# A change to a kernel

A Trainium2 kernel in raw Bass. Each change is traced through the code before it is run; then its result is given, and at the end why.

## The inputs

From the reference program:

~~~python
D_MODEL = 2048
BATCH = 1
SEQ = 128
DEPTH = 1
DEC_BATCH = 1
DEC_SEQ = 512
PAST_LEN = 128
GRID_W = 64
RW_HEADS = 16
RW_HEAD = 64
RW_DIM = RW_HEADS * RW_HEAD
DECAY_LORA = 64
AAA_LORA = 64
GATE_LORA = 128
RW_LN_EPS = 64e-5
HG_HEADS = 8
HG_DK = 128
HG_DV = 128
HG_KDIM = HG_HEADS * HG_DK
HG_VDIM = HG_HEADS * HG_DV
HG_CHUNK = 32
N_EXPERTS = 16
EXPERT_FF = 1024
CAPACITY_FACTOR = 2
NORM_EPS = 1e-6
N_MOD = 6
RW_COLS = 3 * RW_DIM + 2 * DECAY_LORA + 2 * AAA_LORA + GATE_LORA
HG_COLS = 3 * HG_KDIM + 2 * HG_VDIM
GATE_COLS = 2 * D_MODEL
IN_COLS = RW_COLS + HG_COLS + GATE_COLS
kernel_name = 'hybrid_rwkv7_hgrn2_ecmoe_diffusion_step'
_drawn_inputs = setup_inputs
def setup_inputs(seed: int = 0) -> dict:
    key = jax.random.key(seed)
    ks = iter(jax.random.split(key, 32))
    nrm = lambda shape, scale: jax.random.normal(next(ks), shape, jnp.float32) * scale
    uni = lambda shape, lo, hi: jax.random.uniform(next(ks), shape, jnp.float32, lo, hi)
    D = D_MODEL
    return {
        'x_prompt': nrm((BATCH, SEQ, D), 1.0),
        'x_sample': nrm((DEC_BATCH, DEC_SEQ, D), 1.0),
        'c': nrm((DEC_BATCH, D), 1.0),
        'state_rwkv': nrm((DEC_BATCH, DEPTH, 2, RW_HEADS, RW_HEAD, RW_HEAD), 0.5),
        'state_hgrn': nrm((DEC_BATCH, DEPTH, 2, HG_HEADS, HG_DK, HG_DV), 0.5),
        'c_ctx': nrm((D,), 1.0),
        'norm1_g': 1.0 + nrm((DEPTH, D), 0.02),
        'norm2_g': 1.0 + nrm((DEPTH, D), 0.02),
        'final_norm_g': 1.0 + nrm((D,), 0.02),
        'ada_w': nrm((DEPTH, D, N_MOD * D), D ** -0.5),
        'ada_b': nrm((DEPTH, N_MOD * D), 0.02),
        'w_in': nrm((DEPTH, D, IN_COLS), D ** -0.5),
        'rw_mu': uni((DEPTH, 2, RW_COLS), 0.0, 0.5),
        'rw_w0': uni((DEPTH, 2, RW_DIM), -5.0, 1.0),
        'rw_w2': nrm((DEPTH, 2, DECAY_LORA, RW_DIM), 0.5 * DECAY_LORA ** -0.5),
        'rw_a0': nrm((DEPTH, 2, RW_DIM), 0.5),
        'rw_a2': nrm((DEPTH, 2, AAA_LORA, RW_DIM), 0.5 * AAA_LORA ** -0.5),
        'rw_g2': nrm((DEPTH, GATE_LORA, RW_DIM), GATE_LORA ** -0.5),
        'rw_k_k': 0.85 + nrm((DEPTH, RW_DIM), 0.05),
        'rw_k_a': 1.0 + nrm((DEPTH, RW_DIM), 0.05),
        'rw_r_k': nrm((DEPTH, RW_HEADS, RW_HEAD), 0.1),
        'rw_ln_w': 1.0 + nrm((DEPTH, RW_DIM), 0.05),
        'rw_ln_b': nrm((DEPTH, RW_DIM), 0.02),
        'hg_lb': nrm((DEPTH + 1, 2, HG_KDIM), 1.0),
        'hg_norm_g': 1.0 + nrm((DEPTH, HG_VDIM), 0.02),
        'w_br_rwkv': nrm((DEPTH, RW_DIM, D), RW_DIM ** -0.5),
        'w_br_hgrn': nrm((DEPTH, HG_VDIM, D), HG_VDIM ** -0.5),
        'w_out': nrm((DEPTH, D, D), D ** -0.5),
        'moe_router': nrm((DEPTH, D, N_EXPERTS), D ** -0.5),
        'moe_w_gate': nrm((DEPTH, N_EXPERTS, D, EXPERT_FF), D ** -0.5),
        'moe_w_up': nrm((DEPTH, N_EXPERTS, D, EXPERT_FF), D ** -0.5),
        'moe_w_down': nrm((DEPTH, N_EXPERTS, EXPERT_FF, D), EXPERT_FF ** -0.5),
    }
def setup_inputs(seed=0):
    import zlib
    import numpy as np
    out = dict(_drawn_inputs(seed))
    spreads = {}
    factors = {'state_rwkv': 16.63,
     'state_hgrn': 8.0,
     'norm1_g': 2.673,
     'norm2_g': 3.02,
     'final_norm_g': 8.193,
     'rw_ln_w': 3.312,
     'rw_ln_b': 17.669,
     'hg_norm_g': 5.307}
    for name, (base, spread) in spreads.items():
        noise = np.random.default_rng([zlib.crc32(name.encode()), seed]).standard_normal(out[name].shape)
        drawn = base * np.exp(spread * noise) if base else spread * noise
        out[name] = jnp.asarray(drawn.astype(out[name].dtype))
    for name, factor in factors.items():
        out[name] = (out[name] * factor).astype(out[name].dtype)
    return out
~~~

## The kernel

This version passes the check below. Parts that the changes do not touch are left out, as marked.

~~~python
from contextlib import ExitStack, contextmanager
import math
import concourse.bass as bass
from concourse import mybir
P = 128
D = 2048
KT = D // P
NS, NP = 512, 128
T = NS + NP
TT = T // P
GRID_W = 64
RW_HEADS, RW_DIM = 16, 1024
PAIRS = RW_HEADS // 2
L = 64
NCH = T // L
BL = L // 2
HG_HEADS = 8
# ... lines 18 to 22 left out
CAP_S, CAP_P = 2 * NS // NE, 2 * NP // NE
# ... lines 24 to 37 left out
    before = nc.snapshot_sems()
# ... lines 39 to 46 left out
def stage_modulation(nc, I, S):
    with ExitStack() as ctx:
        sb = lambda name, shape, dt=F32: ctx.enter_context(nc.sbuf_tensor(name, shape, dt))
        sg = lambda name: nc.alloc_semaphore("ad_" + name)
        RING, KH, BANKS = 4, KT // 2, 3
# ... lines 52 to 61 left out
        ps = ctx.enter_context(nc.psum_tensor("psA", [P, 8, 512], F32))
# ... lines 63 to 68 left out
        block = ctx.enter_context(nc.Block())
        @block.sync
        def _(sp):
# ... lines 72 to 104 left out
            for i in range(3):
                c = 3 * RW_DIM + i * P
                sp.dma_start(S["slots"][i][:, :, :], I["w_in"][0].rearrange("(k p) n -> p k n", p=P)[:, :, c:c + P])\
                    .then_inc(S["wlora_in"], 16)
        @block.gpsimd
        def _(pool):
# ... lines 111 to 132 left out
            pool.sem_inc(s_const, 1)
# ... lines 134 to 199 left out
        def _(dve):
# ... lines 201 to 219 left out
            for i in range(4):
# ... lines 221 to 227 left out
                dve.sem_inc(s_modT, 1)
                link(nc.vector.scalar_tensor_tensor(out=A1[:, js, :], in0=modT[:, KT + 4 * i:KT + 4 * i + 4, :], scalar=1.0,
                                                    in1=bcast(ptab[:, 2, G1 + 4 * i:G1 + 4 * i + 4], 2, 2), op0=ALU.add, op1=ALU.mult))
                for j in range(4 * i, 4 * i + 4):
                    dve.wait_ge(s_xT, j + 1)
                    b = 4 + 2 * (j % 2)
                    nc.vector.tensor_scalar(S["hT"][:, j, 0:NS], ps[:, b, :], A1[:, j, 0:1], modT[:, j, 0:1],
                                            ALU.mult, ALU.add).then_inc(s_h, 1)
                    nc.vector.tensor_scalar(S["hT"][:, j, NS:T], ps[:, b + 1, 0:NP], A1[:, j, 1:2], modT[:, j, 1:2],
# ... lines 237 to 239 left out
HALF = T // 2
# ... lines 241 to 280 left out
def mix_neighbours(nc, link, out, raw, c, mu0, mu1):
    link(nc.vector.tensor_scalar(out, raw, c, None, ALU.mult))
    for cut, w in ((slice(0, NS), GRID_W), (slice(NS, T), NP)):
# ... lines 284 to 294 left out
def stage_lora(nc, I, S):
    with ExitStack() as ctx:
        sb = lambda name, shape, dt=F32: ctx.enter_context(nc.sbuf_tensor(name, shape, dt))
        sg = lambda name: nc.alloc_semaphore(name)
        w = S["slots"]
        raw = S["raw"]
        cl = sb("clora", [P, 3])
        ps = ctx.enter_context(nc.psum_tensor("psL", [P, 8, 512], F32))
        s_p, s_raw, s_v, s_mix, s_th = map(sg, (
            "lora_projected", "lora_raw", "lora_vec", "lora_mixed", "lora_tanh"))
        block = ctx.enter_context(nc.Block())
# ... lines 306 to 332 left out
        def _(dve):
# ... lines 334 to 345 left out
            dve.sem_inc(s_mix, 1)
            dve.wait_ge(s_th, 2)
            link(nc.vector.tensor_scalar(lora[:, 2, :], lora[:, 2, :], 0.5, 0.5, ALU.mult, ALU.add))
def stage_rwkv(nc, I, O, S):
    with ExitStack() as ctx:
        sb = lambda name, shape, dt=F32: ctx.enter_context(nc.sbuf_tensor(name, shape, dt))
# ... lines 352 to 357 left out
        SLOTS = 3
        w = S["slots"]
        raw, mix = S["raw"], sb("mix", [P, 3, T])
        kk, kds, ysum, outr = (sb(n, [P, T]) for n in ("kk", "kds", "ysum", "outr"))
        t1, t2, t3, t4, t5 = (sb(f"t{i}", [P, T]) for i in range(1, 6))
        lor = sb("lorasum", [P, 2, 2, T])
        gate = [sb(f"gate{i}", [P, T]) for i in range(2)]
# ... lines 365 to 382 left out
        ps = ctx.enter_context(nc.psum_tensor("psR", [P, 8, 512], F32))
        block = ctx.enter_context(nc.Block())
# ... lines 385 to 398 left out
        def tile_source(n):
            if n < 3:
                return n * RW_DIM
            r, i = divmod(n - 3, 7)
            if i < 4:
                return GATE0 + (4 * r + i) * P
            return HG0 + (i - 4) * HG_DIM if r == PAIRS - 1 else (i - 4) * RW_DIM + (r + 1) * P
        TILES = 3 + 7 * PAIRS
# ... lines 407 to 418 left out
        def _(sp):
            win = I["w_in"][0].rearrange("(k p) n -> p k n", p=P)
            for n in range(3, TILES):
                sp.wait_ge(sem("tile_done"), n - SLOTS + 1)
                c = tile_source(n)
                sp.dma_start(w[n % SLOTS][:, :, :], win[:, :, c:c + P]).then_inc(S["rw_in"][n % SLOTS], 16)
                if n >= 8 and (n - 8) % 7 == 0 and (n - 8) // 7 + 1 < PAIRS:
# ... lines 426 to 430 left out
            for i in (2, 0, 1):
                n = TILES + (i - TILES) % SLOTS
                sp.wait_ge(sem("tile_done"), n - SLOTS + 1)
# ... lines 434 to 436 left out
        def _(pool):
            for r in range(PAIRS):
# ... lines 439 to 466 left out
            for i in range(2):
                pool.wait_ge(sem(f"gate_out{i}"), 16 * 2 * PAIRS)
            pool.wait_ge(sem("final_out"), 32 * PAIRS)
            pool.wait_ge(sem("outr_out"), 16 * PAIRS)
        @block.tensor
        def _(pe):
            W = lambda name, n: pe.wait_ge(sem(name), n)
            done = [0]
            def fill(count):
                for p in range(done[0], min(done[0] + count, TILES * TILE)):
                    n, i = divmod(p, TILE)
                    h, k = divmod(i, KT)
                    if i == 0:
                        pe.wait_ge(S["rw_in"][n % SLOTS], 16 * (n // SLOTS + 1))
                        if n >= 2:
                            W("tile_taken", n - 1)
                    mm = nc.tensor.matmul(ps[:, 2 * (n % 2) + h, 0:HALF], w[n % SLOTS][:, k, :], S["hT"][:, k, h * HALF:(h + 1) * HALF],
# ... lines 484 to 487 left out
            def sums(lhsT, rhs, b):
# ... lines 489 to 542 left out
            def inverse(r):
# ... lines 544 to 550 left out
                for i in range(LEV):
                    for d in both:
                        for k, (c0, n) in enumerate(HALVES):
# ... lines 554 to 558 left out
                            for c in range(c0, c0 + n):
                                o = cols(4 + q % 4, n, 3 * BL)[:, c - c0, :]
                                if i == 0:
# ... lines 562 to 565 left out
                                    continue
# ... lines 567 to 599 left out
            def through_inverse(r):
# ... lines 601 to 605 left out
                W("tile_taken", min(first_gate(r) + 5, TILES))
# ... lines 607 to 658 left out
            for r in range(PAIRS):
# ... lines 660 to 675 left out
                sums(blockones, t3[:, :], 4).then_inc(sem("kk_sums"), 1)
# ... lines 677 to 696 left out
                sums(blockones, t1[:, :], 4).then_inc(sem("bonus_sums"), 1)
                sums(blockones, ysum[:, :], 6).then_inc(sem("mean_sums"), 1)
                fill(8)
                W("bonus_ready", r + 1)
                sums(g2[r % 2][:, 2, :], lora[:, 2, :], 4).then_inc(sem("gate_sums"), 1)
                W("y_centred", r + 1)
                W("y_squares", r + 1)
                sums(blockones, t2[:, :], 6).then_inc(sem("var_sums"), 1)
                fill(first_gate(r + 1) * TILE - done[0])
        @block.scalar
        def _(act):
# ... lines 708 to 722 left out
            for r in range(PAIRS):
# ... lines 724 to 733 left out
                A(Vn[0][:, :, :].rearrange("p c l -> p (c l)"), ps[:, 6:8, :].rearrange("p a n -> p (a n)")[:, 0:T], ACT.Copy).then_inc(sem("v_taken"), 1)
# ... lines 735 to 784 left out
                A(ysum[:, :], ps[:, 6:8, :].rearrange("p a n -> p (a n)")[:, 0:T], ACT.Copy).then_inc(sem("y_taken"), 1)
# ... lines 786 to 792 left out
        def _(dve):
# ... lines 794 to 803 left out
            for r in range(PAIRS):
                link(V.tensor_copy(pp[:, :], S["ptab"][:, 1, 0:120].rearrange("p (n e) -> p n e", e=PAIRS)[:, :, r]))
# ... lines 806 to 810 left out
                for i in range(3):
                    W("tile_taken", i + 1 if r == 0 else first_gate(r) - 3 + i + 1)
                    mix_neighbours(nc, link, mix[:, i, :], raw[:, i, :], dp[:, i:i + 1], pp[:, i:i + 1], pp[:, 3 + i:4 + i])
                    dve.sem_inc(sem("mixed"), 1)
# ... lines 815 to 848 left out
                dve.sem_inc(sem("raw_free"), 1)
# ... lines 850 to 913 left out
                for d in both:
# ... lines 915 to 919 left out
                    dve.sem_inc(sem("final_taken"), 1)
# ... lines 921 to 931 left out
                W("gate_sums", r + 1)
                if r:
                    W("outr_out", 16 * r)
                did(V.tensor_tensor(as_halves(outr[:, :]), as_halves(t4[:, :]), half_view(ps, 4), ALU.mult), "round_done", r + 1)
HLEV = (1, 2, 4, 8, 16, 32, 64)
HKINDS = 5
HB = 32
def stage_hgrn(nc, I, O, S):
    with ExitStack() as ctx:
        sb = lambda name, shape, dt=F32: ctx.enter_context(nc.sbuf_tensor(name, shape, dt))
        C = S["consts"]
        sems = {}
        def sem(name):
            if name not in sems:
                sems[name] = nc.alloc_semaphore("hg_" + name)
            return sems[name]
        w = S["slots"] + [sb(f"whg{i}", [P, KT, P]) for i in range(3, HKINDS)]
        halfraw = sb("halfraw", [P, 3, T])
        th = sb("hth", [P, 4, T])
        vT, gh = halfraw[:, 1, :], halfraw[:, 2, :]
        q, sgate = sb("hq", [P, T]), sb("sgate", [P, T])
        both = range(2)
        key, incl, excl = ([sb(f"{n}{d}", [P, T]) for d in both] for n in ("key", "incl", "excl"))
        qs, ks = ([sb(f"{n}{d}", [P, T]) for d in both] for n in ("qs", "ks"))
        att = sb("att", [P, TT, P])
        near = sb("attnear", [P, TT, HB])
        kn = [sb(f"kn{d}", [P, TT, P]) for d in both]
        vn = sb("vn", [P, TT, P])
        st = [sb(f"hst{d}", [P, TT - 1, P]) for d in both]
        fin = sb("hfin", [P, 2, P])
        o1, rt, osq = (S["raw"][:, i, :] for i in range(3))
        HAVE = 3
        w_in = S["hg_in"] + [sem(f"w_in{i}") for i in range(3, HKINDS)]
        lbp = sb("lbp", [P, 3, 16])
        NL = len(HLEV)
        NEAR = 1 + sum(1 for m in HLEV if 2 * m <= HB)
# ... lines 968 to 974 stand in the diff
        TILES = HG_HEADS * HKINDS
        def tok(b, c):
            return ps[:, b + c // 4, (c % 4) * P:(c % 4 + 1) * P]
        def seg(ap, m, half):
            return ap.rearrange("p (j a r) -> p j a r", a=2, r=m)[:, :, half, :]
        grams = lambda r, g: (NL + 1) * r + g + 1
        gram_bank = lambda g: 6 - 2 * (g % 2)
        def blocks_of(g):
            m = HLEV[g - 1] if g else 1
            if 2 * m <= HB:
                return HB, [(s, s) for s in quarter]
            w = m
            parts = [slice(w * i, w * i + w) for i in range(P // w)]
            return w, [(s, parts[i ^ 1]) for i, s in enumerate(parts)]
        @block.sync
        def _(sp):
            win = I["w_in"][0].rearrange("(k p) n -> p k n", p=P)
            s0 = lambda d: I["state_hgrn"][0, 0, d].rearrange("h k v -> (h k) v")
            s1 = lambda d: O["new_state_hgrn"][0, 0, d].rearrange("h k v -> (h k) v")
            def load(n):
                r, i = divmod(n, HKINDS)
                if r:
                    sp.wait_ge(sem("projected"), n - HKINDS + 1)
                c = HG0 + i * HG_DIM + r * P
                sp.dma_start(w[i][:, :, :], win[:, :, c:c + P]).then_inc(w_in[i], 16)
            for n in range(3, HKINDS):
                load(n)
            sp.dma_start(S["br"][:, 0], S["outr"].rearrange("n p t -> p n t")).then_inc(S["outr_in"], 16)
            for n in range(HKINDS + HAVE, 2 * HKINDS):
                load(n)
            for r in range(HG_HEADS):
                ahead = r + 2 < HG_HEADS
                if r:
                    sp.wait_ge(sem("states_used"), r)
                for d, c in ((0, 0), (1, TT - 2)):
                    sp.dma_start(st[d][:, c, :], s0(d)[r * P:(r + 1) * P, :]).then_inc(sem("s0_in"), 16)
# ... lines 1011 to 1018 left out
                if r == HG_HEADS - 2:
                    sp.wait_ge(sem("projected"), TILES)
                    merge_weights(sp, I, S, 0)
                    merge_weights(sp, I, S, 1)
            sp.wait_ge(sem("fin_out"), 32 * HG_HEADS)
        @block.gpsimd
        def _(pool):
# ... lines 1026 to 1030 left out
            link(nc.gpsimd.memset(hm[:, :, :], 0.0))
            link(nc.gpsimd.tensor_copy(hm[:, 0, :], C["ident"][:, :]))
            for l, m in enumerate(HLEV[:NEAR - 1]):
                nj = P // (2 * m)
                for d in both:
                    v = seg(hm[:, 1 + l, :], m, 1 - d)
                    link(nc.gpsimd.memset(v, 1.0))
                    link(nc.gpsimd.affine_select(out=v, in_=v, compare_op=ALU.is_ge, fill=0.0, base=-m * d,
                                                 pattern=[[-2 * m, nj], [0, m]], channel_multiplier=1))
                    link(nc.gpsimd.affine_select(out=v, in_=v, compare_op=ALU.is_ge, fill=0.0, base=m - 1 + m * d,
                                                 pattern=[[2 * m, nj], [0, m]], channel_multiplier=-1))
            for s in quarter:
                link(nc.gpsimd.tensor_copy(hn[s, :, :], hm[s, :, s]))
            pool.sem_inc(sem("masks_made"), 1)
            for r in range(HG_HEADS):
                pool.wait_ge(sem("att_taken"), (NL + 1) * r + NEAR)
                if r:
                    pool.wait_ge(sem("o_sums"), r)
                for s in quarter:
                    nc.gpsimd.tensor_copy(att[s, :, s], near[s, :, :]).then_inc(sem("near_placed"), 1)
        @block.tensor
        def _(pe):
            W = lambda name, n: pe.wait_ge(sem(name), n)
            ident = C["ident"][:, :]
            done = [HAVE * TILE]
            def fill(count):
                for p in range(done[0], min(done[0] + count, TILES * TILE)):
                    n, k2 = divmod(p, TILE)
                    h, k = divmod(k2, KT)
                    r, i = divmod(n, HKINDS)
                    b = 2 * (n % 2)
                    if k2 == 0:
                        pe.wait_ge(w_in[i], 16 * (r if i < HAVE else r + 1))
                        if n >= 2:
                            W("raw_taken", n - 1)
                    mm = nc.tensor.matmul(ps[:, b + h, 0:HALF], w[i][:, k, :], S["hT"][:, k, h * HALF:(h + 1) * HALF],
                                          start=(k == 0), stop=(k == KT - 1))
# ... lines 1068 to 1073 stand in the diff
                    for s, t in pairs:
                        mm = nc.tensor.matmul(ps[s, gram_bank(g), c * w:(c + 1) * w], k[:, c * P + s.start:c * P + s.stop],
                                              q[:, c * P + t.start:c * P + t.stop], start=True, stop=True)
                return mm
            pe.sem_inc(sem("projected"), HAVE)
            fill((HKINDS - HAVE) * TILE)
            for r in range(HG_HEADS):
                W("raw_taken", HKINDS * r + 4)
                if r:
                    W("o_scaled", r)
                for c in range(TT):
                    mm = nc.tensor.transpose(tok(4, c), vT[:, c * P:(c + 1) * P], ident)
                mm.then_inc(sem("v_turned"), 1)
                fill(18)
                W("diag_ready", r + 1)
                gram(0, qs[1], q).then_inc(sem("grams"), 1)
                W("vn_ready", r + 1)
                for l in range(NL):
                    W("scaled", 4 * (NL * r + l + 1))
                    if l:
# ... lines 1094 to 1099 stand in the diff
                        W("att_taken", (NL + 1) * (r + 1))
                    for c in range(TT):
                        mm = nc.tensor.transpose(tok(4 + 2 * d, c), ks[d][:, c * P:(c + 1) * P], ident)
                    mm.then_inc(sem("k_turned"), 1)
                fill(8)
                for d in both:
                    W("kn_ready", 2 * r + d + 1)
                    for c in range(TT):
# ... lines 1108 to 1113 stand in the diff
                    mm = nc.tensor.matmul(tok(4, c), vn[:, c, :], att[:, c, :], start=True, stop=(c == TT - 1))
                    if c < TT - 1:
                        for d in both:
# ... lines 1117 to 1122 stand in the diff
                mm.then_inc(sem("norm_sums"), 1)
                fill(min((r + 2) * HKINDS * TILE, TILES * TILE) - done[0])
        @block.scalar
        def _(act):
            W = lambda name, n: act.wait_ge(sem(name), n)
            A = nc.scalar.activation
            W("lb_diff", 1)
            A(lbp[:, 0, :], lbp[:, 0, :], ACT.Tanh, scale=0.5).then_inc(sem("lb_tanh"), 1)
            def take_raw(r, kinds):
                for i in kinds:
                    n = HKINDS * r + i
                    if n >= HAVE:
                        W("projected", n + 1)
                    if r:
                        W("raw_free", r)
                    src = half_view(ps, 2 * (n % 2)) if n >= HAVE else as_halves(S["raw"][:, i, :])
                    raw = {0: (0, 0.5), 3: (1, 1.0), 4: (2, 0.5)}.get(i)
                    tan = {0: 0, 1: 1, 2: 2, 4: 3}.get(i)
                    if tan is not None:
                        t = A(as_halves(th[:, tan, :]), src, ACT.Tanh, scale=0.5)
                    if raw is not None:
                        t = A(as_halves(halfraw[:, raw[0], :]), src, ACT.Copy, scale=raw[1])
                    t.then_inc(sem("raw_taken"), 1)
            take_raw(0, range(HKINDS))
            for r in range(HG_HEADS):
                last = r == HG_HEADS - 1
                W("v_turned", r + 1)
                A(vn[:, :, :].rearrange("p a b -> p (a b)"), wide(4), ACT.Copy).then_inc(sem("vn_ready"), 1)
                if not last:
                    take_raw(r + 1, range(3))
                for d in both:
                    W("k_turned", 2 * r + d + 1)
                    A(kn[d][:, :, :].rearrange("p a b -> p (a b)"), wide(4 + 2 * d), ACT.Copy).then_inc(sem("kn_ready"), 1)
                if not last:
                    take_raw(r + 1, (3,))
                W("o_sums", r + 1)
                A(osq[:, :], wide(4), ACT.Square).then_inc(sem("o_squares"), 1)
# ... lines 1160 to 1164 left out
        def _(dve):
# ... lines 1166 to 1184 left out
            for r in range(HG_HEADS):
                W("raw_taken", HKINDS * (r + 1))
# ... lines 1187 to 1200 left out
                dve.sem_inc(sem("raw_free"), 1)
# ... lines 1202 to 1208 left out
                def grow(l):
                    m = HLEV[l]
                    wide_t = lambda a: a.broadcast_to([P, T // (2 * m), m])
# ... lines 1212 to 1220 left out
                def take(g):
                    W("grams", grams(r, g))
                    w, pairs = blocks_of(g)
                    sums = ps[:, gram_bank(g), 0:TT * w].rearrange("p (c t) -> p c t", t=w)
                    if g < NEAR:
                        did(V.copy_predicated(near[:, :, :], i32(bcast(hn[:, g, :], TT, 1)), sums), "att_taken", grams(r, g))
                        return
                    for s, t in pairs:
                        ins = V.tensor_copy(att[s, :, t], sums[s])
                    did(ins, "att_taken", grams(r, g))
                scale(0)
                W("scaled", 4 * NL * r + 4)
                grow(0)
                if r:
                    W("near_placed", 4 * r)
                take(0)
                for l in range(NL):
                    if l + 1 < NL:
                        scale(l + 1)
                        W("scaled", 4 * (NL * r + l + 2))
                        grow(l + 1)
                    take(l + 1)
                for d in both:
                    V.tensor_tensor(ks[d][:, :], key[d][:, :], excl[d][:, :], ALU.mult).then_inc(sem("state_factors"), 1)
                    V.tensor_tensor(qs[d][:, :], q[:, :], incl[d][:, :], ALU.mult).then_inc(sem("state_factors"), 1)
                W("state_factors", 4 * (r + 1))
                W("s0_in", 32 * (r + 1))
                if r:
                    W("fin_out", 32 * r)
                for d in both:
                    W("kv_sums", 2 * r + d + 1)
                    did(V.tensor_copy(fin[:, d, :], tok(4 + 2 * d, TT - 1)), "fin_ready", 2 * r + d + 1)
                for j in range(TT - 2):
                    for d in both:
                        c, c2 = (j, j + 1) if d == 0 else (TT - 2 - j, TT - 3 - j)
                        e = c * P + (P - 1 if d == 0 else 0)
                        step(V.scalar_tensor_tensor(out=st[d][:, c2, :], in0=st[d][:, c, :], scalar=incl[d][:, e:e + 1],
                                                    in1=tok(4 + 2 * d, c), op0=ALU.mult, op1=ALU.add))
                    W("vector_line", line[0])
                dve.sem_inc(sem("states_ready"), 1)
                W("norm_root", r + 1)
                dve.sem_inc(sem("states_used"), 1)
                link(V.reciprocal(rt[:, :], rt[:, :]))
                did(V.tensor_tensor(o1[:, :], wide(4), rt[:, :], ALU.mult), "o_scaled", r + 1)
                did(V.scalar_tensor_tensor(out=S["br"][:, 1, r, :], in0=o1[:, :], scalar=S["ptab"][:, 2, HGN + r:HGN + r + 1], in1=sgate[:, :],
                                           op0=ALU.mult, op1=ALU.mult), "round_done", r + 1)
def merge_weights(sp, I, S, j):
# ... lines 1268 to 1273 stand in the diff
        sg = lambda name: ctx.enter_context(nc.semaphore("mg_" + name))
        SLOTS, RING, KQ = 2, 5, 4
        w, br = S["slots"], S["br"]
        th = [sb(f"gth{s}", [P, 2, T]) for s in range(SLOTS)]
        m1, m2 = (S["slots"][2][:, 5 * i:5 * i + 5, :].rearrange("p k n -> p (k n)") for i in range(2))
        spare = S["spare"]
        part = [spare[:, 512 * i:512 * i + 512] for i in range(2)]
        piece = [S["hT"][:, :, :].rearrange("p k t -> p (k t)")[:, i * 2048:(i + 1) * 2048].rearrange("p (k n) -> p k n", k=KQ)
                 for i in range(RING)]
        wideb = [spare[:, 1024:1536], S["slots"][2][:, 10:14, :].rearrange("p k n -> p (k n)")]
        GATES = {0: ("g1b", 0), 1: ("g1b", 1), 2: ("g1b", 2), 3: ("g1b", 3), 12: ("g2b", 0), 13: ("g2b", 1), 14: ("g2b", 2), 15: ("g2b", 3)}
# ... lines 1285 to 1291 stand in the diff
        s_wide = [sg(f"bias_in{i}") for i in range(2)]
# ... lines 1293 to 1300 stand in the diff
            for j in range(KT):
                if j >= SLOTS:
                    sp.wait_ge(s_branch, 2 * (j - SLOTS) + 2)
                    merge_weights(sp, I, S, j)
                if j >= SLOTS:
                    sp.wait_ge(s_mix, j - SLOTS + 1)
                for g in range(2):
                    sp.dma_start(th[j % SLOTS][:, g, :], S["gates"][j + g * KT]).then_inc(s_th[j % SLOTS], 16)
                c = 8 + j
                if j in GATES:
                    n = wides(j) - 1
                    if n >= 2:
                        sp.wait_ge(s_modT, folds([i for i in GATES if wides(i) == n - 1][0]))
                    sp.dma_start(wideb[n % 2][:, :], I["ada_b"][0, c * 512:(c + 1) * 512].partition_broadcast(P)).then_inc(s_wide[n % 2], 16)
                for q in range(KQ):
                    n = KQ * j + q
                    if n >= RING:
                        sp.wait_ge(s_used, n - RING + 1)
                    sp.dma_start(piece[n % RING], ada[:, q * KQ:(q + 1) * KQ, c * 512:(c + 1) * 512]).then_inc(s_ada[n % RING], 16)
        @block.tensor
        def _(pe):
            def fold(j, s=0):
                pe.wait_ge(s_part, j + 1)
                if j or s:
                    pe.wait_ge(s_modT, (folds(j - 1) if j else 0) + s)
                if j in GATES:
                    mm = nc.tensor.matmul(ps[:, 7, :], S["pickb"][:, s, :], part[j % 2][:, :], start=True, stop=True)
                else:
                    for c in range(4):
                        mm = nc.tensor.matmul(ps[:, 7, 2 * c:2 * c + 2], part[j % 2][:, c * P:(c + 1) * P], pick[:, :], start=True, stop=True)
                mm.then_inc(s_mod, 1)
            for j in range(KT):
                pe.wait_ge(s_w[j % SLOTS], 32 * (j // SLOTS + 1))
# ... lines 1334 to 1341 stand in the diff
                        mm = nc.tensor.matmul(PROMPT(j, g), lhsT, br[:, g, k, NS:T], start=(k == 0), stop=(k == PAIRS - 1))
                    mm.then_inc(s_branch, 1)
                if j:
                    fold(j - 1)
                for q in range(KQ):
                    n = KQ * j + q
                    pe.wait_ge(s_ada[n % RING], 16 * (n // RING + 1))
                    for t in range(4):
                        mm = nc.tensor.matmul(ps[32 * t:32 * t + 32, 6, :], cond[:, KQ * q + t, :], piece[n % RING][:, t, :],
                                              start=(q == 0), stop=(q == KQ - 1))
                    mm.then_inc(s_used, 1)
                if j - 1 in GATES:
                    fold(j - 1, 1)
            fold(KT - 1)
            fold(KT - 1, 1)
        @block.scalar
        def _(act):
            for j in range(KT):
                act.wait_ge(s_used, KQ * (j + 1))
                if j >= 2:
                    act.wait_ge(s_mod, folds(j - 2))
                nc.scalar.activation(part[j % 2][:, :], ps[:, 6, :], ACT.Copy).then_inc(s_part, 1)
        @block.vector
        def _(dve):
            def mod(j):
                c = 2 * KT + 4 * j
                if j in GATES:
                    name, i = GATES[j]
                    n = wides(j) - 1
                    dve.wait_ge(s_wide[n % 2], 16 * (n // 2 + 1))
                    for s in range(2):
                        dve.wait_ge(s_mod, (folds(j - 1) if j else 0) + s + 1)
                        nc.vector.scalar_tensor_tensor(out=S[name][:, s, i * 512:(i + 1) * 512], in0=wideb[n % 2][:, :], scalar=0.5,
                                                       in1=ps[:, 7, :], op0=ALU.mult, op1=ALU.add).then_inc(s_modT, 1)
                    return
                dve.wait_ge(s_mod, folds(j))
                nc.vector.tensor_tensor(modT[:, c:c + 4, :], ps[:, 7, 0:8].rearrange("p (n s) -> p n s", s=2),
                                        bcast(ptab[:, 0, c:c + 4], 2, 2), ALU.add).then_inc(s_modT, 1)
            for j in range(KT):
                s = j % SLOTS
                dve.wait_ge(s_th[s], 32 * (j // SLOTS + 1))
                if j:
                    dve.wait_ge(s_mix, j)
                for g, m in enumerate((m1, m2)):
                    dve.wait_ge(s_branch, 2 * j + g + 1)
# ... lines 1387 to 1393 stand in the diff
                nc.vector.tensor_tensor(S["mergedT"][:, j, NS:T], th[s][:, 0, NS:T], th[s][:, 1, NS:T], ALU.add).then_inc(s_mix, 1)
                if j:
                    mod(j - 1)
            mod(KT - 1)
            dve.wait_ge(s_modT, folds(KT - 1))
            nc.vector.scalar_tensor_tensor(out=S["A2"][:, :, :], in0=modT[:, 4 * KT:5 * KT, :], scalar=1.0,
                                           in1=bcast(ptab[:, 2, G2:G2 + KT], 2, 2), op0=ALU.add, op1=ALU.mult).then_inc(s_A2, 1)
            dve.wait_ge(s_mix, KT)
            dve.wait_ge(s_A2, 1)
def stage_out_norm(nc, I, S):
    with ExitStack() as ctx:
        sb = lambda name, shape, dt=F32: ctx.enter_context(nc.sbuf_tensor(name, shape, dt))
        sg = lambda name: ctx.enter_context(nc.semaphore("on_" + name))
        RING, NG = 8, 4
        w = [S["slots"][i // 2][:, 8 * (i % 2):8 * (i % 2) + 8, :].rearrange("p k n -> p (k n)").rearrange("p (k n) -> p k n", k=2)
             for i in range(6)] + [sb(f"wout{i}", [P, 2, 512]) for i in range(6, RING)]
        rows = S["br"].rearrange("p g r t -> p (g r t)").rearrange("p (t n) -> p t n", t=TT)
        spare = S["spare"]
        prod = [spare[:, 512 * i:512 * i + 512] for i in range(2)]
        wr, part = sb("wr", [P, KT, 32]), sb("rpart", [P, P])
        diag, junk = sb("diag", [P, P]), spare[:, 1024:1536]
        ssq, var, root, rstd = sb("ssq2", [P, TT, NG]), sb("var2", [P, TT]), sb("root2", [P, TT]), sb("rstd2", [P, TT])
        mx, sm, ex = sb("mx", [P, TT]), sb("sm", [P, TT]), sb("ex", [P, TT, NE])
        ps = ctx.enter_context(nc.psum_tensor("psO", [P, 8, 512], F32))
        s_w = [sg(f"w_in{s}") for s in range(RING)]
        s_acc = [sg(f"x1_stored{t}") for t in range(TT)]
        (s_x, s_r, s_z, s_used, s_o, s_p, s_x1, s_q, s_v, s_root, s_rstd, s_diag, s_ht, s_h2a, s_h2d, s_rt, s_rc, s_lg, s_lr, s_ex,
         s_hn, s_hrow) = map(sg, (
            "x_in", "router_in", "router_zeroed", "w_used", "out_sums", "products", "x1_ready", "squares", "vector_line", "root", "rstd",
            "diagonal", "h2_turned", "h2_act", "h2_vec", "router_sums", "router_copied", "logits", "logits_ready", "exps",
            "h2_normed", "h2_stored"))
        block = ctx.enter_context(nc.Block())
        mT, g1b, A2, modT = S["mergedT"], S["g1b"], S["A2"], S["modT"]
        h2T = S["hT"]
        LAST = NG - 1
        bank = lambda n, t: (5 * n + t) % 8 if n < LAST else (7, 0)[t % 2]
# ... lines 1430 to 1433 left out
        def _(sp):
            wo = I["w_out"][0].rearrange("(k p) n -> p k n", p=P)
            def weights(i):
                n, k = divmod(i, KT // 2)
# ... lines 1438 to 1467 left out
        def _(pe):
# ... lines 1469 to 1499 left out
            for n in range(LAST):
# ... lines 1501 to 1514 left out
                pe.sem_inc(s_used, 1)
# ... lines 1516 to 1639 left out
def expert_ring(S):
    flat = lambda t: t.rearrange("p k n -> p (k n)")
    br = S["br"].rearrange("p g r t -> p (g r t)")
    many = [flat(S["mergedT"][:, :, :]), flat(S["hT"][:, :, :]), br]
    five = lambda t: [t[:, i * 2048:(i + 1) * 2048] for i in range(5)]
    return five(many[0]) + [flat(t[:, :, :]) for t in S["slots"][:1]] + five(many[1]) + five(many[2])
# ... lines 1646 to 1654 left out
def stage_experts(nc, I, S):
    with ExitStack() as ctx:
        sb = lambda name, shape, dt=F32: ctx.enter_context(nc.sbuf_tensor(name, shape, dt))
        sg = lambda name: ctx.enter_context(nc.semaphore("ex_" + name))
# ... lines 1659 to 1668 left out
        RING = len(ring)
        xr = [sb(f"xr{i}", [P, D]) for i in range(2)]
        xg = [sb(f"xg{i}", [P, KT, M]) for i in range(2)]
        yrow = [S["spare"], S["slots"][2][:, :, :].rearrange("p k n -> p (k n)")]
        room = S["slots"][1][:, :, :].rearrange("p k n -> p (k n)")
# ... lines 1674 to 1681 left out
        ps = ctx.enter_context(nc.psum_tensor("psE", [P, 8, 512], F32))
# ... lines 1683 to 1690 left out
        block = ctx.enter_context(nc.Block())
# ... lines 1692 to 1737 left out
        def _(pe):
            ident = S["consts"]["ident"]
            T = nc.tensor.transpose
# ... lines 1741 to 1747 left out
            def columns(e, b):
# ... lines 1749 to 1752 left out
                for k in range(n):
                    mm = T(ps[:, XBANK[b], k * M:(k + 1) * M], xr[e % 2][0:M, (k0 + k) * P:(k0 + k + 1) * P], ident[0:M, 0:M])
                mm.then_inc(s_xT, 1)
            def gate_up(e):
                if e:
                    pe.wait_ge(s_hid, e)
                for what in gu(e):
# ... lines 1760 to 1775 left out
                    if k == KT // KC - 1 and g == 1:
                        mm.then_inc(s_gus, 1)
                        pe.wait_ge(s_gus, e + 1)
                        pe.sem_inc(free, 1)
                    else:
                        mm.then_inc(free, 1)
            def turn(e):
# ... lines 1783 to 1785 left out
                for m in range(FT // 4):
                    mm = T(ps[:, 7, m * P:(m + 1) * P], hidp[:, m * P:(m + 1) * P], ident[:, :])
                mm.then_inc(s_ht, 1)
                for m in range(FT // 2):
                    mm = T(ps[:, 6, m * P:(m + 1) * P], hid[:, m * P:(m + 1) * P], ident[:, :])
                mm.then_inc(s_ht, 1)
            def down(e):
# ... lines 1793 to 1795 left out
                for what in dn(e):
# ... lines 1797 to 1806 left out
                    if m == FT - 1:
                        mm.then_inc(s_down, 1)
                        pe.wait_ge(s_down, e + 1)
                        pe.sem_inc(free, 1)
                    else:
                        mm.then_inc(free, 1)
            for t in range(TT - 1):
                T(ps[0:NE, 0, t * P:(t + 1) * P], S["aff"][:, t, :], ident[:, :])
# ... lines 1815 to 1854 left out
        def _(dve):
# ... lines 1856 to 1902 left out
            link(V.tensor_copy(left[32:32 + NE, 0:NP], ps[32:32 + NE, 1, 0:NP]))
# ... lines 1904 to 1910 left out
            link(V.tensor_scalar(rankI[32:32 + NE, MS:M], rankI[32:32 + NE, MS:M], float(NS), None, ALU.add))
# ... lines 1912 to 1933 left out
def stage_final(nc, I, O, S):
    with ExitStack() as ctx:
        sb = lambda name, shape, dt=F32: ctx.enter_context(nc.sbuf_tensor(name, shape, dt))
        sg = lambda name: ctx.enter_context(nc.semaphore("fi_" + name))
# ... lines 1938 to 1942 left out
        block = ctx.enter_context(nc.Block())
# ... lines 1944 to 1967 left out
            dve.wait_ge(s_g, 16)
            for t in range(TT):
                dve.wait_ge(s_root, t + 1)
                V.reciprocal(rs[:, t:t + 1], root[:, t:t + 1]).then_inc(s_r, 1)
                dve.wait_ge(s_r, t + 1)
                dve.wait_ge(s_x[t], 16)
                V.scalar_tensor_tensor(out=y[:, t, :], in0=x[:, t, :], scalar=rs[:, t:t + 1], in1=g[:, :],
                                       op0=ALU.mult, op1=ALU.mult).then_inc(s_y, 1)
def build_layer(nc, I, O):
    with ExitStack() as ctx:
        sb = lambda name, shape, dt=F32: ctx.enter_context(nc.sbuf_tensor(name, shape, dt))
        S = {"consts": {"ident": sb("ident", [P, P]), "bd": sb("bdmask", [P, 1, 2, L]), "cm": sb("cmask", [P, 6, L]),
                        "ci": sb("cident", [P, L]), "ns": sb("nstart", [P, T]), "ones": sb("ones", [P, P]), "eps": sb("epsv", [P, 2])},
             "ptab": sb("ptab", [P, 3, P]), "modT": sb("modT", [P, 96, 2]),
             "cond": sb("cond", [P, KT, 32]), "pick": sb("pick", [P, 2]), "pickb": sb("pickb", [P, 2, P]),
             "pick16": sb("pick16", [P, NE]),
             "A1": sb("A1", [P, KT, 2]), "A2": sb("A2", [P, KT, 2]), "aff": sb("aff", [P, TT, NE]),
             "gates": nc.dram_tensor("gates_scratch", (2 * KT, P, T), F32, kind="Internal").ap(),
             "outr": nc.dram_tensor("outr_scratch", (PAIRS, P, T), F32, kind="Internal").ap(),
             "acc": nc.dram_tensor("acc_scratch", (T, D), F32, kind="Internal").ap(),
             "h2rows": nc.dram_tensor("h2_scratch", (T, D), F32, kind="Internal").ap(),
             }
        many = lambda name, n: [ctx.enter_context(nc.semaphore(f"{name}{i}")) for i in range(n)]
        S["wlora_in"], S["outr_in"] = ctx.enter_context(nc.semaphore("wlora_in")), ctx.enter_context(nc.semaphore("outr_in"))
        S["rw_in"], S["lw_in"], S["hg_in"], S["mg_in"], S["ex_in"] = (many(n, c) for n, c in (
            ("rw_tile_in", 3), ("lw_in", 2), ("hg_tile_in", 3), ("mg_tile_in", 2), ("ex_piece_in", EARLY)))
        with nc.sbuf_tensor("hT", [P, KT, T], F32) as hT, nc.sbuf_tensor("slot0", [P, KT, P], F32) as w0,\
                nc.sbuf_tensor("slot1", [P, KT, P], F32) as w1, nc.sbuf_tensor("slot2", [P, KT, P], F32) as w2,\
                nc.sbuf_tensor("spare", [P, D], F32) as spare:
            S["hT"], S["slots"], S["spare"] = hT, [w0, w1, w2], spare
            S["raw"] = spare[:, 0:3 * T].rearrange("p (a t) -> p a t", a=3)
            with nc.sbuf_tensor("lora", [P, 3, T], F32) as lora, nc.sbuf_tensor("lw", [P, 2, 3, P], F32) as lw:
                S["lora"], S["lw"] = lora, lw
                with cleared_semaphores(nc):
                    stage_modulation(nc, I, S)
                    stage_lora(nc, I, S)
# ... lines 2004 to 2009 stand in the diff
                    S["g2b"], S["mergedT"] = g2b, mergedT
# ... lines 2011 to 2016 stand in the diff
        return S
_INS = ["x_prompt", "x_sample", "c", "state_rwkv", "state_hgrn", "c_ctx", "norm1_g", "norm2_g", "final_norm_g",
        "ada_w", "ada_b", "w_in", "rw_mu", "rw_w0", "rw_w2", "rw_a0", "rw_a2", "rw_g2", "rw_k_k", "rw_k_a", "rw_r_k",
        "rw_ln_w", "rw_ln_b", "hg_lb", "hg_norm_g", "w_br_rwkv", "w_br_hgrn", "w_out", "moe_router",
        "moe_w_gate", "moe_w_up", "moe_w_down"]
_OUTS = [("y_prompt", (1, NP, D)), ("y_sample", (1, NS, D)), ("new_state_rwkv", (1, 1, 2, RW_HEADS, 64, 64)),
         ("new_state_hgrn", (1, 1, 2, HG_HEADS, P, P))]
def kernel(**inputs):
    import numpy as _np
    import concourse.bacc as _bacc
    from concourse.bass_utils import run_bass_kernel_spmd as _run
    nc = _bacc.Bacc("TRN2", target_bir_lowering=False, num_devices=1)
    arrays, I, O = {}, {}, {}
    for name in _INS:
        a = _np.ascontiguousarray(inputs[name])
        arrays[f"in_{name}"] = a
        I[name] = nc.dram_tensor(f"in_{name}", a.shape, F32, kind="ExternalInput").ap()
    for name, shape in _OUTS:
        O[name] = nc.dram_tensor(f"out_{name}", shape, F32, kind="ExternalOutput").ap()
    build_layer(nc, I, O)
    r = _run(nc, [arrays], core_ids=[0])
    return tuple(r.results[0][f"out_{name}"] for name, _ in _OUTS)
~~~

## The check

Each version is built for the chip and then run in the instruction-level simulator with its race detector on. The run must end, and the outputs must be finite and agree with the reference within bounds. A version can fail by a data race, a semaphore race, a deadlock, NaN or inf, wrong values, a read of memory that it has not written, or a refusal by the build. The simulator fills memory that was never written with NaN and refuses most reads of bytes that still belong to an earlier tile. The race detector takes semaphore waits and drains, with what follows from them, as order. Queue order serves between TensorE's matmuls and transposes, except in the row-tile case below; on another engine it does not order a compute instruction's write after an earlier compute instruction's read, whatever the distance. It also counts as data races, when nothing orders them, two engines on one PSUM bank and 32-partition quadrant, reads included; two matmuls from different row tiles of one tiling mode into one bank and quadrant; and two Pool instructions in which different Q7 cores both read or both write the same 16 partitions, the cores being counted from each operand's start partition. A wait on an engine's compute instruction covers its earlier compute instructions. Most reads of SBUF or PSUM bytes last written under another tensor's name are refused, padding included.

## Change 1, to the kernel above

~~~diff
--- before.py
+++ after.py
@@ -968,7 +968,7 @@
         hm = sb("hmask", [P, NEAR, P])
         hn = sb("hnear", [P, NEAR, HB])
         quarter = [slice(HB * i, HB * i + HB) for i in range(P // HB)]
-        ps = ctx.enter_context(nc.psum_tensor("psH", [P, 8, 512], F32))
+        ps = S["psB"]
         block = ctx.enter_context(nc.Block())
         wide = lambda b: ps[:, b:b + 2, :].rearrange("p a n -> p (a n)")[:, 0:T]
         TILE = 2 * KT
@@ -1068,6 +1068,19 @@
                     if k2 == TILE - 1:
                         mm.then_inc(sem("projected"), 1)
                     done[0] = p + 1
+            begun = [0]
+            def branch(count):
+                for p in range(begun[0], begun[0] + count):
+                    j, k = divmod(p, PAIRS)
+                    if p == 0:
+                        W("raw_taken", TILES)
+                        pe.wait_ge(S["outr_in"], 16)
+                    if k == 0:
+                        pe.wait_ge(S["mg_in"][j], 32)
+                    lhsT = S["slots"][j][:, k, :]
+                    nc.tensor.matmul(ps[:, j, :], lhsT, S["br"][:, 0, k, 0:NS], start=(k == 0), stop=(k == PAIRS - 1))
+                    nc.tensor.matmul(ps[:, 2 + j, 0:NP], lhsT, S["br"][:, 0, k, NS:T], start=(k == 0), stop=(k == PAIRS - 1))
+                    begun[0] = p + 1
             def gram(g, k, q):
                 w, pairs = blocks_of(g)
                 for c in range(TT):
@@ -1094,6 +1107,8 @@
                         W("att_taken", (NL + 1) * r + l)
                     gram(l + 1, ks[l % 2], qs[l % 2]).then_inc(sem("grams"), 1)
                     fill(14)
+                    if r == HG_HEADS - 1 and l:
+                        branch(2)
                 for d in both:
                     W("state_factors", 2 * (2 * r + d + 1))
                     if d == 0:
@@ -1108,6 +1123,8 @@
                         mm = nc.tensor.matmul(tok(4 + 2 * d, c), kn[d][:, c, :], vn[:, c, :], start=True, stop=True)
                     mm.then_inc(sem("kv_sums"), 1)
                 fill(8)
+                if r == HG_HEADS - 1:
+                    branch(2)
                 W("states_ready", r + 1)
                 W("near_placed", 4 * (r + 1))
                 for c in range(TT):
@@ -1117,6 +1134,8 @@
                             mm = nc.tensor.matmul(tok(4, c), st[d][:, c, :], qs[d][:, c * P:(c + 1) * P], start=False, stop=(d == 1))
                 mm.then_inc(sem("o_sums"), 1)
                 fill(8)
+                if r == HG_HEADS - 1:
+                    branch(AHEAD * PAIRS - begun[0])
                 W("o_squares", r + 1)
                 for h in range(2):
                     mm = nc.tensor.matmul(ps[:, 6 + h, 0:HALF], C["ones"][:, :], osq[:, h * HALF:(h + 1) * HALF], start=True, stop=True)
@@ -1268,6 +1287,7 @@
     for g, name in enumerate(("w_br_rwkv", "w_br_hgrn")):
         src = I[name][0].rearrange("(k p) n -> p k n", p=P)
         sp.dma_start(S["slots"][j % 2][:, PAIRS * g:PAIRS * (g + 1), :], src[:, :, j * P:(j + 1) * P]).then_inc(S["mg_in"][j % 2], 16)
+AHEAD = 2
 def stage_merge(nc, I, S):
     with ExitStack() as ctx:
         sb = lambda name, shape, dt=F32: ctx.enter_context(nc.sbuf_tensor(name, shape, dt))
@@ -1285,7 +1305,7 @@
         folds = lambda j: sum(2 if i in GATES else 1 for i in range(j + 1))
         wides = lambda j: sum(1 for i in range(j + 1) if i in GATES)
         cond, pick, ptab, modT = S["cond"], S["pick"], S["ptab"], S["modT"]
-        ps = ctx.enter_context(nc.psum_tensor("psM", [P, 8, 512], F32))
+        ps = S["psB"]
         s_w = S["mg_in"]
         s_th = [sg(f"tanh_in{s}") for s in range(SLOTS)]
         s_ada = [sg(f"ada_in{i}") for i in range(RING)]
@@ -1293,8 +1313,8 @@
         (s_branch, s_m, s_mix, s_used, s_part, s_mod, s_modT, s_A2) = map(sg, (
             "branch_sums", "products", "merged", "piece_used", "chunk_copied", "mod_sums", "mod_ready", "norm2_factor"))
         block = ctx.enter_context(nc.Block())
-        SAMPLE = lambda j, g: ps[:, 3 * (j % 2) + g, :]
-        PROMPT = lambda j, g: ps[:, 3 * (j % 2) + 2, g * NP:(g + 1) * NP]
+        SAMPLE = lambda j, g: ps[:, j % 2 + 4 * g, :]
+        PROMPT = lambda j, g: ps[:, 2 + j % 2, g * NP:(g + 1) * NP]
         @block.sync
         def _(sp):
             ada = I["ada_w"][0].rearrange("(k p) n -> p k n", p=P)
@@ -1334,8 +1354,9 @@
                 if j >= 2:
                     pe.wait_ge(s_m, 3 * (j - 1))
                 for g in range(2):
-                    if j == 0:
-                        pe.wait_ge(S["outr_in"], 16)
+                    if j < AHEAD and g == 0:
+                        pe.sem_inc(s_branch, 1)
+                        continue
                     for k in range(PAIRS):
                         lhsT = w[j % SLOTS][:, PAIRS * g + k, :]
                         nc.tensor.matmul(SAMPLE(j, g), lhsT, br[:, g, k, 0:NS], start=(k == 0), stop=(k == PAIRS - 1))
@@ -1387,7 +1408,7 @@
                     nc.vector.scalar_tensor_tensor(out=m[:, 0:NS], in0=th[s][:, g, 0:NS], scalar=1.0, in1=SAMPLE(j, g),
                                                    op0=ALU.add, op1=ALU.mult).then_inc(s_m, 1)
                 nc.vector.scalar_tensor_tensor(out=th[s][:, :, NS:T], in0=th[s][:, :, NS:T], scalar=1.0,
-                                               in1=ps[:, 3 * (j % 2) + 2, 0:2 * NP].rearrange("p (g n) -> p g n", g=2),
+                                               in1=ps[:, 2 + j % 2, 0:2 * NP].rearrange("p (g n) -> p g n", g=2),
                                                op0=ALU.add, op1=ALU.mult).then_inc(s_m, 1)
                 dve.wait_ge(s_m, 3 * j + 3)
                 nc.vector.tensor_tensor(S["mergedT"][:, j, 0:NS], m1[:, 0:NS], m2[:, 0:NS], ALU.add)
@@ -2004,6 +2025,8 @@
                     stage_rwkv(nc, I, O, S)
             with nc.sbuf_tensor("branches", [P, 2, PAIRS, T], F32) as br:
                 S["br"] = br
+                sums = ExitStack()
+                S["psB"] = sums.enter_context(nc.psum_tensor("psB", [P, 8, 512], F32))
                 with cleared_semaphores(nc):
                     stage_hgrn(nc, I, O, S)
                 with nc.sbuf_tensor("g2b", [P, 2, D], F32) as g2b, nc.sbuf_tensor("mergedT", [P, KT, T], F32) as mergedT:
@@ -2011,6 +2034,7 @@
                     with nc.sbuf_tensor("g1b", [P, 2, D], F32) as g1b:
                         S["g1b"] = g1b
                         stage_merge(nc, I, S)
+                        sums.close()
                         stage_out_norm(nc, I, S)
                     stage_experts(nc, I, S)
         stage_final(nc, I, O, S)
~~~

### Trace

1. The hunks in order.
 - stage_hgrn `ps`: own tensor psH becomes `S["psB"]`, 8 banks.
 - New `branch(count)`: matmuls into banks 0..1 (`ps[:, j, :]`) and 2..3 (`ps[:, 2 + j, 0:NP]`), reading slots 0/1 and `br[:, 0]`; waits on raw_taken, outr_in, mg_in.
 - Calls in the last round: `branch(2)` for l = 1..6, `branch(2)` after kv_sums, the remainder after o_sums.
 - `AHEAD = 2`.
 - stage_merge `ps` becomes `S["psB"]`; SAMPLE moves to bank `j%2 + 4g`, PROMPT to bank `2 + j%2`.
 - The PE loop of merge skips g = 0 for j < 2 with `pe.sem_inc(s_branch, 1)`, and drops the outr_in wait.
 - The DVE prompt operand follows the bank.
 - build_layer opens psB before the cleared_semaphores block and closes it after stage_merge.

2. Counts in `branch`. AHEAD * PAIRS = 16 steps. Calls: l = 1..6 gives 12, then 2 gives 14, then 16 - 14 = 2. Step p = 0..7 has j = 0, p = 8..15 has j = 1. Each (j, k) issues one sample matmul of 512 columns (a whole bank) and one prompt matmul of 128 columns, start at k = 0, stop at k = 7. All 16 complete.

3. Do these banks collide with hgrn's own use? Projections use `b = 2 * (n % 2)`, banks 0..3. TILES = 40; the last tile is 39. The wait `W("raw_taken", TILES)` at p = 0 needs 40 takes by ScalarE: `take_raw(r + 1, range(3))` and `(3,)`, with kind 4 in a left-out line or lines. The DVE round waits `raw_taken` at HKINDS*(r+1) = 40 for r = 7 before any of that round's scaling, so 40 must be reached before round 7's `scaled`. Thus it closes with no cycle: PE itself waits on `scaled` of round 7 beforehand.

4. Is every tile filled before round 7? At the end of round r, fill reaches min((r+2)*5*32, 1280); at r = 6 that is 1280. So fills in round 7 are empty and banks 0..3 have no projection. ScalarE's reads of those banks are finished by raw_taken 40. Gram banks are 6 and 4: width 5*128 = 640 columns, or 160 for HB, spanning banks 4..7. `tok(4..)`, `tok(6..)` and `wide(4)` lie in 4..7, norm sums in 6 and 7. Banks 0..3 are free, as far as the printed lines show; ScalarE's left-out lines 1160 to 1164 follow norm_sums and are presumably on 6 and 7, which cannot be read here.

5. Are the slots loaded? The merge weights for j = 0, 1 are issued on the sync queue at `r == HG_HEADS - 2` (r = 6) after `projected` 40. That wait is on PE's fill at the end of round 6. In the sync loop at r = 6, `states_used` 6 is awaited first, which needs DVE's increment in round 5. Lines 1011 to 1018 precede the wait and may include loads and fin stores of round 6. Question: could sync block on something in round 7? If a left-out line waits fin_ready of round 6, that comes from round 6's DVE, before PE's round 7. PE waits for mg_in in round 7 at l = 1; sync needs only projected 40 (end of PE round 6) and round-6 events. At r = 7 the s0 loads wait for states_used 7, from DVE round 6. No round-7 PE progress is required. Closed.

6. mg_in value: each merge_weights gives two DMAs of 16 on `S["mg_in"][j % 2]`, so 32 for both. `pe.wait_ge(S["mg_in"][j], 32)` is the full total; the next load for slot 0 is in stage_merge. The same semaphores serve merge's `pe.wait_ge(s_w[j % SLOTS], 32*(j//SLOTS+1))`. Two DMAs sharing one semaphore are both complete at 32. Is mg_in cleared between stages? It is allocated in build_layer outside cleared_semaphores, and merge already relied on the carry-over.

7. outr_in: the DMA writes `br[:, 0]` in hgrn's sync; one DMA, 16. Awaited at p = 0 now, formerly at merge j = 0. Merge no longer waits: its g = 0 reads for j >= 2 follow on the same engine, PE, after the earlier wait. Does the removal leave other engines reading `br[:, 0]`? Only PE reads br in the merge printed. The DMA reads S["outr"], ordering unchanged. The write to `br[:, 1, r]` by DVE touches other bytes; merge reads it at g = 1, behind the Block end.

8. Accumulation and hidden bits. The Trainium skill says `start` clears the written bits of the whole bank in the quadrants written. In hgrn, banks 0/1 hold sample sums, 2/3 hold prompt columns 0:128. In merge, j = 0 g = 1 writes SAMPLE bank 4 and PROMPT bank 2 columns 128:256 with start at k = 0. That clears bits of bank 2 but not data; prompt g = 0 is finished at k = 7, so its sum stays. Fine; the earlier layout did likewise within a bank.

9. Bank plan of merge: j even uses 0, 4, 2; j odd 1, 5, 3; ada chunk sums bank 6, mod sums bank 7. All disjoint. Reuse: j = 2 writes bank 0 after `s_m >= 3*(j-1)` = 3, all of j = 0's products. s_m counts three per j, in order. Closed. DVE reading bank 2 for j = 0 (prompt) happens after `s_branch >= 2`, i.e. after g = 1's stop, while PE may write bank 3 for j = 1. Does DVE read `m1` from bank 0 at s_branch >= 1 while PE writes bank 4 and 2? Different banks.

10. Ordering of the early sums into DVE. `pe.sem_inc(s_branch, 1)` is a sequencer increment, and the Trainium skill's PSUM page warns that such an increment can fire while a matmul is in flight. Here DVE reads bank 0 at s_branch 1, j = 0. What completes branch's matmuls? In hgrn, after the last `branch` the PE issues the norm matmul with `.then_inc(sem("norm_sums"), 1)`; ScalarE and DVE wait on it (norm_root) and DVE's round_done follows. The skill states matmuls complete in program order, so norm_sums covers branch. The check says a wait on an engine's compute instruction covers its earlier compute instructions. Closed for data into bank 0.

11. Semaphore order of s_branch: does this plain increment mix with a matmul's? Sequence on PE: j = 0: sem_inc to 1; g = 1's 8 pairs, `mm.then_inc(s_branch, 1)` to 2; then at j = 1: `pe.sem_inc` fires from the sequencer possibly before j = 0's g = 1 matmul has completed. The value could reach 2 by j = 1's plain increment while j = 0's g = 1 is in flight. What stands between? At j = 1: `pe.wait_ge(s_w[1], 32)` is met already; `if j >= 2` does not apply. Before that, j = 0's tail: `if j: fold` skipped; the q loop waits s_ada and issues ada matmuls with then_inc(s_used), with no wait on an s_used by PE; `if j - 1 in GATES`: -1 is not. So no PE wait covers the matmul j = 0 g = 1 before `sem_inc` of j = 1.

12. Follow it on. DVE waits `s_branch, 2*0+1+1` = 2 for SAMPLE(0, 1), bank 4, and PROMPT. Increments that can meet it: j = 0 g = 1's completion, or j = 1's plain increment. Is there an indirect order? s_ada pieces 0..3: RING is 5, so pieces 0..4 are loaded without waiting for s_used. The waits of j = 0 on pieces 0..3 do not come from PE. So no order exists through those. The PE lines between are printed: nothing drains. The passing code elsewhere puts `pe.wait_ge(s_gus, e + 1)` before `pe.sem_inc(free, 1)`, and dve waits before its sem_inc.

13. The first one, j = 0's sem_inc, precedes any matmul increment of s_branch, so it is safe. In hgrn, `pe.sem_inc(sem("projected"), HAVE)` is likewise first. So only j = 1's is exposed; wait for 2 can be met by different increments, and the DVE read of bank 4 or 2 then is not ordered after the matmuls.

14. Other places: psB in hgrn and merge is one tensor name, so the early sums are read under the name that wrote them, and sums.close() comes before psO. psR is released before psB opens, since stage_rwkv's ExitStack ended. Operands are 4-byte PSUM reads, with SBUF weights; legal. SBUF grows by nothing.

15. Weighing: bank plan, counts and early weights hold. The fault is the plain increment of s_branch at j = 1, unordered after the completion increment of j = 0's second group. A detector that tracks increments should report the DVE wait for 2 as satisfiable by different increments, and the unprotected read of bank 4 is the same fault seen as a data race. In simulated time the ada matmuls of j = 0 and their DMA waits likely separate the two, so values would come out right, but no order is stated. The forecast is a semaphore race, with a data race next.

Verdict before the run: it fails with a semaphore race (chance of passing: 14 in 100).

### Result

The version failed with a semaphore race.

~~~text
SemaphoreRace: PE (I-25331) increments semaphore 127:mg_branch_sums from 2 to 3 and is not ordered after DVE (I-26273)'s wait for it >= 2, which can be met by PE (I-25309) (incremented it to 2) and also by this update: on hardware the wait may pass after either.
~~~

## Trying a fix

Steps 11 and 12 found it: PE I-25309 is the j = 0, g = 1 matmul raising mg_branch_sums to 2, and I-25331 is the j = 1 `pe.sem_inc(s_branch, 1)`, raising it to 3. Either can meet DVE I-26273's wait for 2. A PE wait for 2 must precede I-25331.

~~~diff
--- before.py
+++ after.py
@@ -1356,4 +1356,6 @@
                 for g in range(2):
                     if j < AHEAD and g == 0:
+                        if j:
+                            pe.wait_ge(s_branch, 2 * j)
                         pe.sem_inc(s_branch, 1)
                         continue
~~~

PE's wait for 2 orders the plain increment after the matmul completion that DVE and SP count, so DVE's wait for 2 becomes sound. The count is reachable: PE's own plain increment and g = 1 matmul supply it, so no cycle arises. Later increments come from matmuls in order. Banks and totals are unchanged. What remains is a fault hidden behind this one, perhaps in a left-out line; the traced bank plan makes that unlikely. Chance of passing: 90 in 100.

The patched version passed the check.

The pass confirms that a PE wait for count 2 before the plain increment of j = 1 removes the semaphore race. It shows no second fault behind it, and the patched version was not run on a chip. This cures the fault and keeps the early sums.

## Why change 1 failed

The rule behind the message: an increment that can also meet a wait races with it when it is ordered neither after the wait nor after the increments that the wait counted. Before change 1 each increment of `s_branch` was `mm.then_inc(s_branch, 1)`, and matmuls complete in program order.

The Trainium skill's PSUM page says a sequencer increment can fire while a matmul is in flight, so on a chip DVE could read bank 4 or bank 2 early (not run). SP's reload of slot 0 at j = 2 is not exposed: at j = 1 SP has already waited for `s_used` up to 3, which matmuls issued after the j = 0 sums raise.

The trace in hindsight. The forecast was right. Steps 11 and 12 decided it, and they hold.

Step 4 is false in "width 5*128 = 640 columns, or 160 for HB": `blocks_of` gives w = 32 or 64, so a gram takes 160 or 320 columns of one bank. The free banks 0 to 3 stand. Step 9 is false in "i.e. after g = 1's stop": as steps 11 and 12 show, a count of 2 does not prove that stop in the failing version.

Steps 3, 4, 5 and 10 rested partly on left-out lines. The patched version keeps the early sums and banks, which settles those doubts for the check. Step 15's data race is the same fault; the patched version lacks it. Its remark on simulated time was a guess.

To carry over. When skipped matmul work is replaced by a plain `sem_inc` on a semaphore that matmul completions also raise, check, for each wait that the increment could also meet, that it is ordered after that wait or after the completions that the wait counts; a wait on the engine before the increment is one way.
